# A change to a kernel

A Trainium2 kernel in raw Bass. Each change is traced through the code before it is run; then its result is given, and at the end why.

## The inputs

From the reference program:

~~~python
D_MODEL = 1024
BATCH = 1
SEQ = 1024
DEPTH = 1
ATTN_HEADS = 8
ATTN_KV_HEADS = 2
ATTN_HEAD_DIM = 64
WINDOW = 128
ATTN_BLOCK = 128
NUM_BUCKETS = 32
MAX_DISTANCE = 128
GLA_HEADS = 4
GLA_DK = 64
GLA_DV = 128
GLA_GATE_RANK = 16
GLA_GATE_NORM = 16.0
GLA_CHUNK = 64
D_FF = 4 * D_MODEL
EPS = 1e-6
N_MOD = 6
ATTN_Q = ATTN_HEADS * ATTN_HEAD_DIM
ATTN_KV = ATTN_KV_HEADS * ATTN_HEAD_DIM
GLA_K = GLA_HEADS * GLA_DK
GLA_V = GLA_HEADS * GLA_DV
SPLIT_SIZES = (ATTN_Q, ATTN_KV, ATTN_KV, GLA_K, GLA_K, GLA_V, GLA_V, GLA_GATE_RANK)
SPLIT_POINTS = tuple(int(s) for s in np.cumsum(SPLIT_SIZES)[:-1])
D_IN = int(sum(SPLIT_SIZES))
D_MIX = ATTN_Q + GLA_V
kernel_name = "hybrid_swa_gla_adaln_layer"
_drawn_inputs = setup_inputs
def setup_inputs(seed: int = 0) -> dict:
    key = jax.random.key(seed)
    ks = jax.random.split(key, 14)
    nrm = jax.random.normal
    f32 = jnp.float32
    return {
        "x": nrm(ks[0], (BATCH, SEQ, D_MODEL), f32),
        "c": nrm(ks[1], (BATCH, D_MODEL), f32),
        "w_ada": nrm(ks[2], (DEPTH, D_MODEL, N_MOD * D_MODEL), f32) * (0.5 * D_MODEL ** -0.5),
        "b_ada": nrm(ks[3], (DEPTH, N_MOD * D_MODEL), f32) * 0.01,
        "w_in": nrm(ks[4], (DEPTH, D_MODEL, D_IN), f32) * D_MODEL ** -0.5,
        "w_gate_up": nrm(ks[5], (DEPTH, GLA_GATE_RANK, GLA_K), f32) * GLA_GATE_RANK ** -0.5,
        "b_gate": nrm(ks[6], (DEPTH, GLA_K), f32) * 0.1,
        "gla_norm_g": 1.0 + 0.01 * nrm(ks[7], (DEPTH, GLA_DV), f32),
        "attn_sinks": nrm(ks[8], (DEPTH, ATTN_HEADS), f32) * 0.5,
        "rel_bias": nrm(ks[9], (NUM_BUCKETS, ATTN_HEADS), f32) * 0.5,
        "w_out": nrm(ks[10], (DEPTH, D_MIX, D_MODEL), f32) * D_MIX ** -0.5,
        "w_mlp_in": nrm(ks[11], (DEPTH, D_MODEL, D_FF), f32) * D_MODEL ** -0.5,
        "w_mlp_out": nrm(ks[12], (DEPTH, D_FF, D_MODEL), f32) * D_FF ** -0.5,
        "final_norm_g": 1.0 + 0.01 * nrm(ks[13], (D_MODEL,), f32),
    }
def setup_inputs(seed=0):
    import zlib
    import numpy as np
    out = dict(_drawn_inputs(seed))
    spreads = {}
    factors = {'b_ada': 3.586,
     'b_gate': 7.848,
     'gla_norm_g': 8.0,
     'attn_sinks': 8.0,
     'rel_bias': 3.143,
     'final_norm_g': 5.525}
    for name, (base, spread) in spreads.items():
        noise = np.random.default_rng([zlib.crc32(name.encode()), seed]).standard_normal(out[name].shape)
        drawn = base * np.exp(spread * noise) if base else spread * noise
        out[name] = __import__('jax').numpy.asarray(drawn.astype(out[name].dtype))
    for name, factor in factors.items():
        out[name] = (out[name] * factor).astype(out[name].dtype)
    return out
~~~

## The kernel

This version passes the check below. Parts that the changes do not touch are left out, as marked.

~~~python
import numpy as np
import concourse.bass as bass
from concourse import mybir
from concourse.alu_op_type import AluOpType as ALU
F32 = mybir.dt.float32
F32R = mybir.dt.float32r
I32 = mybir.dt.int32
ACT = mybir.ActivationFunctionType
AX = mybir.AxisListType
ds = bass.ds
P = 128
D = 1024
T = 1024
KT = D // P
NT = T // P
HALF = 512
HEADS = 8
DH = 64
BUCKETS = 32
MAX_DISTANCE = 128
GLA_HEADS = 4
DK = 64
DV = 128
CHUNK = 64
RANK = 16
GATE_NORM = 16.0
EPS = 1e-6
FF = 4096
GROUP = 512
NG = FF // GROUP
NCH = T // CHUNK
Q0, K0, V0, QG0, KG0, VG0, GO0, Z0 = 0, 512, 640, 768, 1024, 1280, 1792, 2304
SLOT = 2048
LOWEST = -3.0e38
KIB = 1024
DGE_SCRATCH = 2048
SLOT_F, SLOT_T, SLOT_O, SLOT_M = 0, 5, 9, 13
G_N1 = 0
G_F = G_N1 + 16
G_N1_HALVES = (G_N1, G_N1 + 10)
G_F_FIRST = (G_N1 + 8, G_N1 + 18)
G_Z = G_F + 20
G_V = G_Z + 2
G_G = G_V + 2
G_T = G_G + 4
G_O = G_T + 16
G_N2 = G_O + 32
G_M = G_N2 + 16
G_N2_HALVES = (G_N2, G_N2 + 10)
G_M_FIRST = (G_N2 + 8, G_N2 + 18)
SLOT_LAST = SLOT_M + 4 * NG - 1
def bucket_of(dist):
    max_exact = BUCKETS // 2
    d = np.maximum(dist, 0)
    large = max_exact + (np.log(np.maximum(d, max_exact) / max_exact)
                         / np.log(MAX_DISTANCE / max_exact) * (BUCKETS - max_exact)).astype(np.int32)
    return np.where(d < max_exact, d, np.minimum(large, BUCKETS - 1)).astype(np.int32)
def constants():
    onehot = np.zeros((BUCKETS + 1, 384), np.float32)
    dist = 255 - np.arange(384)
    valid = (dist >= 0) & (dist < P)
    onehot[np.where(valid, bucket_of(dist), BUCKETS), np.arange(384)] = 1.0
    j, i = np.arange(P)[:, None], np.arange(P)[None, :]
    tri = ((j <= i) & (j // CHUNK == i // CHUNK)).astype(np.float32)
    return {"identity": np.eye(P, dtype=np.float32), "reversal": np.eye(P, dtype=np.float32)[::-1].copy(), "bucket_onehot": onehot, "chunk_causal": tri}
class Chain:
    def __init__(self, eng, sem):
        self.eng, self.sem, self.count, self.turn, self.per_turn = eng, sem, 0, None, 0
    def link(self, instruction):
        instruction.then_inc(self.sem, 1)
        self.count += 1
        if self.turn is None:
            self.eng.wait_ge(self.sem, self.count)
        else:
            self.eng.wait_ge(self.sem, self.turn * self.per_turn + self.count)
    def enter(self, turn, per_turn):
        self.turn, self.per_turn, self.start = turn, per_turn, self.count
    def leave(self, turns):
        assert self.count - self.start == self.per_turn, (self.count, self.start, self.per_turn)
        self.count = self.start + turns * self.per_turn
        self.turn = None
def build(nc, x, c, w_ada, b_ada, w_in, w_gate_up, b_gate, gla_norm_g, attn_sinks, rel_bias,
# ... lines 83 to 90 left out
    bias_rows = nc.dram_tensor("bias_rows", [HEADS, 384], F32, kind="Internal")
    base = DGE_SCRATCH + 128
    def at(kib, name, shape, dt=F32):
        return nc.alloc_sbuf_tensor_at(name, [P, *shape], dt, offset=base + int(kib * KIB))
    act_hi = at(0, "act_hi", [KT, T], F32R)
    act_lo = at(32, "act_lo", [KT, T], F32R)
    ada_w_first = at(0, "ada_w_first", [2 * KT, D])
    x_in = at(64, "x_in", [NT, D])
    x_nrm = at(96, "x_nrm", [NT, D])
    q_t = at(64, "q_t", [4, T])
    k_t = at(80, "k_t", [P + T])
    v_tok = at(84.5, "v_tok", [NT + 1, P])
    gq_t = at(89, "gq_t", [2, T])
# ... lines 104 to 115 left out
    prob = at(134, "prob", [HEADS, 2 * P])
# ... lines 117 to 120 left out
    bias = at(146, "bias", [HEADS, 2 * P])
# ... lines 122 to 144 left out
    def vec(n):
        taken[0] += n
        return small[:, taken[0] - n:taken[0]]
    c_in, c_exp, cond = vec(KT), vec(KT), vec(KT)
    ada_col = vec(6 * KT)
# ... lines 150 to 159 left out
    bank = [nc.alloc_psum_tensor(f"bank{i}", [P, 512], F32) for i in range(8)]
    def sem(name):
        return nc.alloc_semaphore(name)
# ... lines 163 to 165 left out
    s_zeros = sem("mask_and_state_zeros")
# ... lines 167 to 175 left out
    s_gated, s_hi, s_lo = (sem(n) for n in ("raw_gated", "slot_hi", "slot_lo"))
    s_full, s_free = sem("psum_full"), sem("psum_free")
# ... lines 178 to 182 left out
    s_act = sem("act_stage")
# ... lines 184 to 186 left out
    s_sg_e, s_sg, s_sg_full = sem("silu_exp"), sem("silu_ready"), sem("g_out_full")
    s_sc_full, s_sc_free, s_nm, s_exp, s_pn = (
        sem(n) for n in ("scores_full", "scores_read", "neg_max", "exps", "probs_ready"))
    s_pt_full, s_pt_a, s_pt_v = sem("probs_t_full"), sem("probs_t_by_scalar"), sem("probs_t_by_vector")
# ... lines 191 to 200 left out
    s_vch, s_sch, s_pool = sem("vector_own"), sem("scalar_own"), sem("pool_own")
# ... lines 202 to 207 left out
    LAND = 64
    block = nc.Block()
    with block:
# ... lines 211 to 213 left out
            def ada_first(part):
                for j in range(KT // 2):
                    sp.dma_start(ada_w_first[:, part * KT + 2 * j:part * KT + 2 * j + 2, :],
                                 w_ada_d[:, 2 * j:2 * j + 2, part * D:(part + 1) * D])\
                        .then_inc(s_ada_first[part * KT // 2 + j], 16)
            def fill(s, par, sources):
                if not isinstance(s, int) or s >= 2:
                    sp.wait_ge(s_lo, s - 1)
                for dst, src in sources(par):
                    sp.dma_start(dst, src).then_inc(s_raw[par], 16)
            def raw_k(par):
                return raw[:, par, :].rearrange("p (k c) -> p k c", k=KT)
            def q_columns(s):
                return lambda par: [(raw_k(par)[:, :, m * P + g * DH:m * P + g * DH + DH],
                                     w_in_d[:, :, Q0 + g * 256 + (2 * s + m) * DH:Q0 + g * 256 + (2 * s + m) * DH + DH])
                                    for m in range(2) for g in range(2)]
            def columns(w, c0, width=256):
                return lambda par: [(raw_k(par)[:, 2 * j:2 * j + 2, :], w[:, 2 * j:2 * j + 2, ds(c0, width)])
                                    for j in range(4)]
# ... lines 233 to 248 left out
            def out_rows(c0):
                def parts(par):
                    r = raw_k(par)
                    yield r[0:DH, 0:4, :], w_out_d[0:256, c0:c0 + 256].rearrange("(t p) n -> p t n", p=DH)
                    yield r[DH:P, 0:4, :], w_out_d[256:512, c0:c0 + 256].rearrange("(t p) n -> p t n", p=DH)
                    for j in range(2):
                        yield (r[:, 4 + 2 * j:6 + 2 * j, :],
                               w_out_d[512 + 256 * j:768 + 256 * j, c0:c0 + 256].rearrange("(t p) n -> p t n", p=P))
                return parts
            def down_rows(g, half):
                def parts(par):
                    for j in range(4):
                        yield (raw[:, par, j * 512:(j + 1) * 512],
                               w_down_d[ds(g * GROUP + j * P, P), half * 512:half * 512 + 512])
                return parts
# ... lines 264 to 282 left out
            def pair(g):
                for half in range(2):
                    fill(SLOT_M + 2 + 4 * g + half, (SLOT_M + half) % 2,
                         columns(w_up_d, (g + 1) * GROUP + 256 * half))
                for half in range(2):
                    fill(SLOT_M + 4 + 4 * g + half, (SLOT_M + half) % 2, down_rows(g, half))
# ... lines 289 to 300 left out
        def _(pool):
            pool.memset(ones[:, :], 1.0).then_inc(s_set, 1)
            pool.wait_ge(s_set, 1)
            pool.memset(rel_ext[BUCKETS:BUCKETS + 1, :], LOWEST).then_inc(s_set, 1)
            for part in range(2, 6):
                if part in gate_rows:
                    if part == 5:
                        pool.wait_ge(s_ada_sum, 1)
                    pool.dma_start(ada_b[0:1, :], b_ada[0:1, part * D:(part + 1) * D]).then_inc(s_ada_b, 16)
                if part == 2:
                    pool.wait_ge(s_x[NT - 1], 16)
                for k in range(KT):
                    j = (part - 2) * KT + k
                    if j >= 4:
                        pool.wait_ge(s_ada_used, 2 * KT + j - 3)
                    pool.dma_start(ada_w[:, j % 4, :], w_ada_d[:, k, part * D:(part + 1) * D])\
                        .then_inc(s_ada_w[j % 4], 16)
                if part == 2:
                    pool.wait_ge(s_rows, 1)
                    pool.dma_start(bias_rows.ap(), rows_sb).then_inc(s_rows_out, 16)
            pool.wait_ge(s_ada_used, 6 * KT)
            pool.dma_start(w_gate[0:RANK, :], w_gate_up[0]).then_inc(s_wg, 16)
            with nc.allow_non_contiguous_dma(reason="128 gains, one a partition"):
                pool.dma_start(gain_col, gla_norm_g[0].rearrange("(p a) -> p a", a=1)).then_inc(s_gn, 16)
            pool.wait_ge(s_gate_v, 10)
            pool.memset(a_mask[:, :, :], 0.0).then_inc(s_zeros, 1)
            pool.memset(state_a[:, :, :], 0.0).then_inc(s_zeros, 1)
            for n in range(NT):
                pool.wait_ge(s_g_copy, n + 1)
                pool.tensor_scalar(g_low[:, :], g_copy[:, :], -1.0, 0.0, ALU.mult, ALU.max).then_inc(s_pool, 1)
                pool.wait_ge(s_pool, n + 1)
                pool.wait_ge(s_sg_e, n + 1)
                pool.tensor_tensor(silu_g[:, :], silu_g[:, :], g_low[:, :], ALU.add).then_inc(s_sg_sum, 1)
                pool.wait_ge(s_sigmoid, n + 1)
                pool.tensor_tensor(silu_g[:, :], g_copy[:, :], silu_g[:, :], ALU.mult).then_inc(s_sg, 1)
        @block.tensor
        def _(pe):
            def act(part):
                return act_lo if part else act_hi
            def wsl(part, par):
                return (w_lo if part else w_hi)[:, par, :]
            def stationary_half(par, half, g, turned=None):
                for m in range(2):
                    if not isinstance(g, int) or g + m >= 4:
                        pe.wait_ge(s_free, g + m - 3)
                    n = 0
                    for k in range(KT):
                        if turned is not None and m == 0:
                            pe.wait_ge(s_free, turned + k)
                        for a, b in ((0, 0), (0, 1), (1, 0)):
                            w = wsl(a, par)[:, k * 256 + m * P:k * 256 + m * P + P]
# ... lines 352 to 356 left out
            def stationary_weights(s, par, g):
                pe.wait_ge(s_lo, s + 1)
                for half in range(2):
                    stationary_half(par, half, g + 2 * half)
# ... lines 361 to 377 left out
            def tok_act(a, k, t):
                return act(a)[:, k, t * P:(t + 1) * P]
# ... lines 380 to 398 left out
            def turn_half(src, half, g, nrm):
                pe.wait_ge(s_nrm, nrm)
                for k in range(KT):
                    if g + k >= 4:
                        pe.wait_ge(s_free, g + k - 3)
                    for t in range(4):
                        mm = pe.transpose(bank[(g + k) % 4][:, t * P:(t + 1) * P],
                                          src[:, 4 * half + t, k * P:(k + 1) * P], ident[:, :])
                    mm.then_inc(s_full, 1)
            def turn_and_first_slot(src, norms, halves, first, s, par):
                for half in range(2):
                    turn_half(src, half, halves[half], norms + half + 1)
                    if half == 0:
                        pe.wait_ge(s_lo, s + 1)
                    stationary_half(par, half, first[half], halves[half] + 1)
# ... lines 414 to 461 left out
            def tok(n):
                return slice(n * P, (n + 1) * P)
# ... lines 464 to 476 left out
            def attend(n):
                for g in range(2):
                    pe.wait_ge(s_pt_a, 2 * n + g + 1)
                    pe.wait_ge(s_pt_v, 2 * n + g + 1)
                for g in range(2):
                    for kb in range(2):
                        mm = pe.matmul(bank[2][g * DH:(g + 1) * DH, :], v_tok[:, n + kb, g * DH:(g + 1) * DH],
                                       prob_t[:, g, kb, :], start=(kb == 0), stop=(kb == 1))
                mm.then_inc(s_oa_full, 1)
            def out_turned(n):
                pe.wait_ge(s_og, n + 1)
                for h in range(GLA_HEADS):
                    mm = pe.transpose(bank[4][:, h * P:(h + 1) * P], gla_out[:, h, :], ident[:, :])
                mm.then_inc(s_gt_full, 1)
# ... lines 491 to 515 left out
                for tt in range(2):
                    mm = pe.transpose(bank[6][:, tt * P:(tt + 1) * P], gks_t[:, tt, tok(n)], ident[:, :])
                mm.then_inc(s_ks_full, 1)
            def out_cols(h, rows):
                return bank[(6, 4)[h % 2]][rows, h // 2 * P:(h // 2 + 1) * P]
            def g_out(n, part):
                if part == 0:
                    if n == 0:
                        pe.wait_ge(s_lo, SLOT_T + 4)
                    else:
                        pe.wait_ge(s_pt_v, 2 * n)
                i = 0
                for k in range(KT):
                    for a, b in ((0, 0), (0, 1), (1, 0)):
                        mm = pe.matmul(bank[3][:, part * 256:part * 256 + 256], tok_act(a, k, n),
                                       wsl(b, (SLOT_T + part) % 2)[:, k * 256:(k + 1) * 256],
                                       start=(i == 0), stop=(i == 3 * KT - 1))
                        i += 1
                mm.then_inc(s_sg_full, 1)
            def gla_out_of(n):
                pe.wait_ge(s_at, n + 1)
# ... lines 537 to 551 left out
                for ch, state in enumerate((state_a, state_b)):
                    if ch == 1:
                        pe.wait_ge(s_st_b, n + 1)
                    elif n > 0:
                        pe.wait_ge(s_st_a, n)
                    else:
                        pe.wait_ge(s_zeros, 2)
                    for h in range(GLA_HEADS):
                        r = slice((h % 2) * DK, (h % 2) * DK + DK)
                        mm = pe.matmul(out_cols(h, slice(ch * CHUNK, (ch + 1) * CHUNK)),
                                       gq_t[r, h // 2, n * P + ch * CHUNK:n * P + (ch + 1) * CHUNK], state[r, h // 2, :],
                                       start=False, stop=True, skip_group_check=True)
                mm.then_inc(s_go_full, 1)
            pe.wait_ge(s_free, G_O)
            pe.wait_ge(s_gate_v, 10)
            front(0, 0, first=True)
# ... lines 568 to 595 left out
            def hidden(buf):
                return lambda a, k, t: (hid_lo if a else hid_hi)[:, buf, k, t * P:(t + 1) * P]
            def up(g, s, base_group):
                for half in range(2):
                    stationary_weights(s + half, (SLOT_M + half) % 2, base_group + 4 * half)
            def down(g_buf, s, base_group):
                for half in range(2):
                    moving_weights(s + half, (SLOT_M + half) % 2, base_group + 8 * half, range(NT),
                                   hidden(g_buf), GROUP // P, 512)
            def pair(g, buf):
                up(g + 1, SLOT_M + 2 + 4 * g, G_M + 8 + 24 * g)
                down(buf, SLOT_M + 4 + 4 * g, G_M + 16 + 24 * g)
# ... lines 608 to 614 left out
        def _(v):
            own = Chain(v, s_vch)
            def gate_slot(s, par, row, kt, width):
                o = raw[:, par, :].rearrange("p (k c) -> p k c", k=kt)
                v.tensor_tensor(o, o, row.unsqueeze(1).broadcast_to([P, kt, width]), ALU.mult).then_inc(s_gated, 1)
            def gate_out_slot(s, par, row):
                o = raw[:, par, :].rearrange("p (k c) -> p k c", k=KT)
                rows = row.unsqueeze(1).broadcast_to([P, KT // 2, 256])
                v.tensor_tensor(o[:, 0:KT // 2], o[:, 0:KT // 2], rows, ALU.mult)
                v.scalar_tensor_tensor(o[:, KT // 2:KT], o[:, KT // 2:KT], gain_col, rows, ALU.mult, ALU.mult)\
                    .then_inc(s_gated, 1)
            def split_lo(s, par):
                v.wait_ge(s_hi, s + 1)
                v.tensor_tensor(w_lo[:, par, :], raw[:, par, :], w_hi[:, par, :], ALU.subtract).then_inc(s_lo, 1)
            def landed(par, count):
                v.wait_ge(s_raw[par], count)
            def full(g):
                v.wait_ge(s_full, g + 1)
            def newton(y, vv, t):
                own.link(v.tensor_tensor(t, y, y, ALU.mult))
                own.link(v.tensor_tensor(t, t, vv, ALU.mult))
                own.link(v.tensor_scalar(t, t, -0.5, 1.5, ALU.mult, ALU.add))
                own.link(v.tensor_tensor(y, y, t, ALU.mult))
            def ada_part(part):
# ... lines 639 to 658 left out
                if part in gate_rows:
                    v.wait_ge(s_ada_used, (part + 1) * KT)
                    v.wait_ge(s_ada_b, 16 if part == 2 else 32)
                    v.tensor_tensor(acc[0:1, :], acc[0:1, :], ada_b[0:1, :], ALU.add).then_inc(s_ada_sum, 1)
            def ada_column(part, nth):
                v.wait_ge(s_ada_full, nth)
                v.scalar_tensor_tensor(ada_col[:, part * KT:(part + 1) * KT], bank[4][:, part * KT:(part + 1) * KT],
                                       1.0 if part in (1, 4) else 0.0, b_col[:, part * KT:(part + 1) * KT],
                                       ALU.add, ALU.add).then_inc(s_ada_col, 1)
            def norm_var(half, norms):
                cols = slice(4 * half, 4 * half + 4)
                v.wait_ge(s_sq, norms + half + 1)
                v.tensor_scalar(var[:, cols], ssq[:, cols], 1.0 / D, EPS, ALU.mult, ALU.add).then_inc(s_var, 1)
            def norm_scale(src, dst, half, norms):
                cols = slice(4 * half, 4 * half + 4)
                v.wait_ge(s_root, norms + half + 1)
                newton(rstd[:, cols], var[:, cols], newt[:, cols])
                for t in range(4 * half, 4 * half + 4):
                    ins = v.tensor_scalar(dst[:, t, :], src[:, t, :], rstd[:, t:t + 1], None, ALU.mult)
                ins.then_inc(s_nrm, 1)
            def norm_lo(half, k, g, stages):
                v.wait_ge(s_act, stages + k + 1)
                v.tensor_tensor(act_lo[:, k, half * HALF:(half + 1) * HALF], bank[(g + k) % 4][:, :],
                                act_hi[:, k, half * HALF:(half + 1) * HALF], ALU.subtract).then_inc(s_free, 1)
            v.wait_ge(s_c_exp, 1)
            own.link(v.tensor_scalar(c_exp, c_exp, 1.0, None, ALU.add))
            own.link(v.reciprocal(c_exp, c_exp))
            own.link(v.tensor_tensor(cond, c_in, c_exp, ALU.mult))
            ada_part(0)
            split_lo(0, 0)
# ... lines 689 to 698 left out
            def features(s, half, g):
                for m in range(2):
                    full(g + m)
                    if s == 3:
                        dst = (k_t[:, P + half * HALF:P + (half + 1) * HALF] if m == 0 else
                               gks_t[:, 0, half * HALF:(half + 1) * HALF])
                    else:
                        buf, tile = dests[s][m]
                        dst = buf[:, tile, half * HALF:(half + 1) * HALF]
                    v.tensor_copy(dst, bank[2 * half + m][:, :]).then_inc(s_free, 1)
            for k in range(KT):
                norm_lo(0, k, G_N1_HALVES[0], 0)
                if k == 2:
                    norm_var(1, 0)
            norm_scale(x_in, x_nrm, 1, 0)
            split_lo(1, 1)
            v.wait_ge(s_rows_full, 1)
            v.tensor_copy(rows_sb, bank[7][0:HEADS, 0:384]).then_inc(s_rows, 1)
            v.wait_ge(s_nrm, 2)
            features(0, 0, G_F_FIRST[0])
            for k in range(KT):
                norm_lo(1, k, G_N1_HALVES[1], KT)
            features(0, 1, G_F_FIRST[1])
            split_lo(2, 0)
            v.memset(v_tok[:, 0, :], 0.0)
            ada_part(2)
            for s in range(1, 5):
                if s == 1:
                    v.wait_ge(s_zhi, 1)
                    v.tensor_tensor(z_lo[:, :, :], z_raw[:, :, :], z_hi[:, :, :], ALU.subtract).then_inc(s_zlo, 1)
                for half in range(2):
                    features(s, half, G_F + 4 * s + 2 * half)
# ... lines 731 to 735 left out
            for half in range(2):
                full(G_Z + half)
                v.tensor_copy(z_t[0:RANK, half * HALF:(half + 1) * HALF], bank[half][0:RANK, :]).then_inc(s_free, 1)
            for half in range(2):
                full(G_V + half)
                v.tensor_copy(v_tok[:, 1 + 4 * half:5 + 4 * half, :], bank[2 + half][:, :].rearrange("p (t d) -> p t d", t=4))\
                    .then_inc(s_free, 1)
            v.wait_ge(s_sink, 32)
            for tt in range(2):
# ... lines 745 to 752 left out
            def gates():
# ... lines 754 to 770 left out
                for tt in range(2):
# ... lines 772 to 776 left out
                    v.tensor_tensor(c3, cum_last3[:, tt, :].unsqueeze(2).broadcast_to([P, NCH, CHUNK]), c3,
                                    ALU.subtract).then_inc(s_gate_v, 1)
                    yield
                    v.wait_ge(s_gate_s, 2 + 3 * tt + 3)
                    v.tensor_tensor(gks_t[:, tt, :], gk_t[:, tt, :], tmp_a[:, :], ALU.mult).then_inc(s_gate_v, 1)
                    v.tensor_tensor(gk_t[:, tt, :], gk_t[:, tt, :], tmp_b[:, :], ALU.mult).then_inc(s_gate_v, 1)
            gate_steps = gates()
            next(gate_steps)
            for s in range(2):
                for t in range(NT):
                    full(G_T + 8 * s + t)
                    src = bank[t % 4][:, 0:256]
                    v.tensor_copy(gv_tok[:, t, 256 * s:256 * s + 256], src).then_inc(s_free, 1)
                    next(gate_steps, None)
                split_lo(s + SLOT_T + 2, (s + SLOT_T) % 2)
            for _ in gate_steps:
                pass
            v.wait_ge(s_free, G_O)
            v.wait_ge(s_bias_read, 1)
            v.wait_ge(s_zeros, 2)
            v.wait_ge(s_lo, SLOT_O)
            def turned(n, g):
                v.wait_ge(s_pt_full, 4 * n + 2 * g + 2)
                v.tensor_copy(prob_t[:, g, 1, :], bank[3][:, :]).then_inc(s_pt_v, 1)
            def scores(n, g, first=False):
                for j in range(2):
                    hp = 2 * g + j
                    v.wait_ge(s_sc_full, 4 * n + hp + 1)
                    if not first and j == 0:
                        v.wait_ge(s_pt_full, 4 * (n - 1) + 2 * g + 2)
                    lo = P if first else 0
                    v.scalar_tensor_tensor(prob[:, 2 * hp:2 * hp + 2, lo:256],
                                           bank[hp % 2][:, :].rearrange("p (h k) -> p h k", h=2)[:, :, lo:256],
                                           DH ** -0.5, bias[:, 2 * hp:2 * hp + 2, lo:256], ALU.mult, ALU.add)\
                        .then_inc(s_sc_free, 1)
                h = slice(4 * g, 4 * g + 4)
                v.wait_ge(s_sc_free, 4 * n + 2 * g + 2)
                own.link(v.tensor_reduce(mx[:, h], prob[:, h, :], AX.X, ALU.max))
                own.link(v.scalar_tensor_tensor(nm[:, h], mx[:, h], -1.0, n_sink[:, h], ALU.mult, ALU.min))
                v.tensor_tensor(sd[:, h], nm[:, h], n_sink[:, h], ALU.subtract).then_inc(s_nm, 1)
            def normalise(n, g):
                h = slice(4 * g, 4 * g + 4)
                v.wait_ge(s_exp, 2 * n + g + 1)
                own.link(v.tensor_tensor(den[:, h], rs[:, h], es[:, h], ALU.add))
                own.link(v.reciprocal(den[:, h], den[:, h]))
                for i in range(4 * g, 4 * g + 4):
                    ins = v.tensor_scalar(prob[:, i, :], prob[:, i, :], den[:, i:i + 1], None, ALU.mult)
                ins.then_inc(s_pn, 1)
            def mix(lo4, hi4, b, wait, count, done):
                v.wait_ge(wait, count)
                v.tensor_tensor(lo4, b[:, :].rearrange("p (t q) -> p t q", t=4), hi4, ALU.subtract).then_inc(done, 1)
            def gla_mask(n):
                for hh in range(2):
                    ins = v.copy_predicated(a_mask[:, hh:GLA_HEADS:2, :],
                                            tri[:, :].bitcast(I32).unsqueeze(1).broadcast_to([P, 2, P]),
                                            bank[(5, 7)[hh]][:, 0:2 * P].rearrange("p (h q) -> p h q", h=2))
                ins.then_inc(s_at, 1)
            def gla_state_b(n):
                v.wait_ge(s_ds_full, n + 1)
                for tt in range(2):
                    ins = v.scalar_tensor_tensor(state_b[:, tt, :], state_a[:, tt, :], dec(n, 0, tt),
                                                 bank[5][:, tt * P:(tt + 1) * P], ALU.mult, ALU.add)
                ins.then_inc(s_st_b, 1)
            def dec(n, ch, tt):
                return decay[:, ds(tt * NCH + 2 * n + ch, 1)]
            def gla_next_state(n):
                v.wait_ge(s_gsq, n + 1)
                v.tensor_scalar(gvar, gss, 1.0 / DV, EPS, ALU.mult, ALU.add).then_inc(s_gvar, 1)
                v.wait_ge(s_st_b, n + 1)
                for tt in range(2):
                    ins = v.scalar_tensor_tensor(state_a[:, tt, :], state_b[:, tt, :], dec(n, 1, tt),
                                                 bank[7][:, tt * P:(tt + 1) * P], ALU.mult, ALU.add)
                ins.then_inc(s_st_a, 1)
            def gla_finish(n):
                v.wait_ge(s_sg, n + 1)
                v.wait_ge(s_grt, n + 1)
                newton(grs, gvar, gnt)
                for h in range(GLA_HEADS):
                    ins = v.scalar_tensor_tensor(gla_out[:, h, :], bank[(6, 4)[h % 2]][:, h // 2 * P:(h // 2 + 1) * P],
                                                 grs[:, h:h + 1], silu_g[:, h * DV:(h + 1) * DV], ALU.mult, ALU.mult)
                ins.then_inc(s_og, 1)
            def mix_attn(n):
                mix(act_lo[:, 0:4, ds(n * P, P)], act_hi[:, 0:4, ds(n * P, P)], bank[2], s_oa_hi, n + 1, s_oa_lo)
            def mix_gla(n):
                mix(act_lo[:, 4:8, ds(n * P, P)], act_hi[:, 4:8, ds(n * P, P)], bank[4], s_gt_hi, n + 1, s_gt_lo)
            own.link(v.memset(prob[:, :, 0:P], LOWEST))
            scores(0, 0, first=True)
            scores(0, 1, first=True)
            v.wait_ge(s_at_full, 1)
            gla_mask(0)
            normalise(0, 0)
            gla_state_b(0)
            normalise(0, 1)
            landed(SLOT_O % 2, LAND * (SLOT_O // 2 + 1))
            v.wait_ge(s_gate_copied, 1)
            v.wait_ge(s_gn, 16)
            gate_out_slot(SLOT_O, SLOT_O % 2, gate1[:, 0:256])
            LINKS = 12
# ... lines 875 to 887 left out
                normalise(n, 1)
                gla_state_b(n)
                own.leave(NT - 1)
            turned(NT - 1, 0)
            turned(NT - 1, 1)
            gla_next_state(NT - 1)
            gla_finish(NT - 1)
            mix_attn(NT - 1)
            mix_gla(NT - 1)
            split_lo(SLOT_O, SLOT_O % 2)
            def gated_out_slot(i):
                so = SLOT_O + i
                landed(so % 2, LAND * (so // 2 + 1))
                gate_out_slot(so, so % 2, gate1[:, 256 * i:256 * (i + 1)])
                split_lo(so, so % 2)
            for s in range(4):
                for t in range(NT):
                    full(G_O + 8 * s + t)
                    if s == 0 and t % 4 == 0:
                        v.wait_ge(s_x1[t // 4], 64)
                    d = x1[:, t, 256 * s:256 * s + 256]
                    v.tensor_tensor(d, bank[t % 4][:, 0:256], d, ALU.add).then_inc(s_free, 1)
                    if s == 0 and t == 3:
                        gated_out_slot(1)
                    if s == 3 and t == 5:
                        norm_var(0, 2)
                    if s == 3 and t == 6:
                        norm_scale(x1, x1_nrm, 0, 2)
                if s < 2:
                    gated_out_slot(s + 2)
                elif s == 2:
                    split_lo(SLOT_M, SLOT_M % 2)
            def up_lo(g, buf, stage, tiles=range(8)):
                for i in tiles:
                    slot, half, m = i // 4, (i // 2) % 2, i % 2
                    v.wait_ge(s_act, stage + i + 1)
                    cols = slice(half * HALF, (half + 1) * HALF)
                    v.tensor_tensor(hid_lo[:, buf, 2 * slot + m, cols], bank[i % 4][:, :],
                                    hid_hi[:, buf, 2 * slot + m, cols], ALU.subtract).then_inc(s_free, 1)
                    if i == 3:
                        yield 0
                yield 1
            for k in range(KT):
                norm_lo(0, k, G_N2_HALVES[0], 16)
                if k == 2:
                    norm_var(1, 2)
            norm_scale(x1, x1_nrm, 1, 2)
            split_lo(SLOT_M + 1, (SLOT_M + 1) % 2)
            next(up_lo(0, 0, 24, range(0, 2)))
            for k in range(KT):
                norm_lo(1, k, G_N2_HALVES[1], 26)
            next(up_lo(0, 0, 32, range(2, 4)))
            def split_gated(s, par, half):
                landed(par, LAND * (s // 2 + 1) if isinstance(s, int) else s * (LAND // 2) + (LAND if par == 0 else LAND // 2))
                gate_slot(s, par, gate2[:, half * 512:half * 512 + 512], GROUP // P, 512)
            p0, p1 = SLOT_M % 2, (SLOT_M + 1) % 2
            def down_add(g, half, last=False):
                for t in range(NT):
                    full(g + t)
                    d = x1[:, t, half * 512:(half + 1) * 512]
                    v.tensor_tensor(d, bank[t % 4][:, :], d, ALU.add).then_inc(s_free, 1)
                    if t == 3:
                        yield 0
                yield 1
# ... lines 952 to 985 left out
            def final_var(t):
                v.wait_ge(s_sq, 4 + t + 1)
                v.tensor_scalar(var[:, t:t + 1], ssq[:, t:t + 1], 1.0 / D, EPS, ALU.mult, ALU.add).then_inc(s_var, 1)
            def final_scale(t):
                v.wait_ge(s_root, 4 + t + 1)
                newton(rstd[:, t:t + 1], var[:, t:t + 1], newt[:, t:t + 1])
                v.scalar_tensor_tensor(x1[:, t, :], x1[:, t, :], rstd[:, t:t + 1], gate1[:, :], ALU.mult, ALU.mult)\
                    .then_inc(s_fin, 1)
# ... lines 994 to 1003 left out
        def _(a):
            a.preload_act_table_set("natural_log_exp_and_others")
            own = Chain(a, s_sch)
            def split_hi(s, par, used, gated=None):
                if gated is not None:
                    a.wait_ge(s_gated, gated)
                else:
                    count = (LAND * (s // 2 + 1) if isinstance(s, int)
                             else s * (LAND // 2) + (LAND if par == 0 else LAND // 2))
                    a.wait_ge(s_raw[par], count)
                if used is not None:
                    a.wait_ge(s_full, used)
                a.activation(w_hi[:, par, :], raw[:, par, :], ACT.Copy).then_inc(s_hi, 1)
            def root(y, vv, t):
                own.link(a.activation(t, vv, ACT.Ln))
                return a.activation(y, t, ACT.Exp, scale=-0.5)
            def squares(src, dst, half, ready):
                for t in range(4 * half, 4 * half + 4):
                    a.wait_ge(*ready(t))
                    ins = a.activation(dst[:, t, :], src[:, t, :], ACT.Square, accum_out=ssq[:, t:t + 1])
                ins.then_inc(s_sq, 1)
            def norm_root(half, norms):
                a.wait_ge(s_var, norms + half + 1)
                root(rstd[:, 4 * half:4 * half + 4], var[:, 4 * half:4 * half + 4], lnv[:, 4 * half:4 * half + 4])\
                    .then_inc(s_root, 1)
            def norm_hi(half, k, g, shift, scale):
                b = bank[(g + k) % 4][:, :]
                a.wait_ge(s_full, g + k + 1)
                own.link(a.activation(b, b, ACT.Identity, bias=ada_col[:, shift * KT + k:shift * KT + k + 1],
                                      scale=ada_col[:, scale * KT + k:scale * KT + k + 1]))
                a.activation(act_hi[:, k, half * HALF:(half + 1) * HALF], b, ACT.Copy).then_inc(s_act, 1)
            a.wait_ge(s_c, 16)
            a.activation(c_exp, c_in, ACT.Exp, scale=-1.0).then_inc(s_c_exp, 1)
            split_hi(0, 0, None)
            squares(x_in, x_nrm, 0, lambda t: (s_x[t], 16))
            norm_root(0, 0)
            squares(x_in, x_nrm, 1, lambda t: (s_x[t], 16))
# ... lines 1041 to 1048 left out
            a.wait_ge(s_z_raw, 16)
            a.activation(z_hi[:, :, :], z_raw[:, :, :], ACT.Copy).then_inc(s_zhi, 1)
            def gate_copy(row, nth):
                a.wait_ge(s_gate_full, nth)
                for h in range(2):
                    ins = a.activation(row[:, h * 512:(h + 1) * 512], bank[5 + h][:, :], ACT.Copy)
                ins.then_inc(s_gate_copied, 1)
# ... lines 1056 to 1061 left out
            for tt in range(2):
                a.wait_ge(s_gate_v, 2 * tt + 1)
                own.link(a.activation(tmp_a[:, :], tmp_a[:, :], ACT.Exp))
                a.activation(tmp_a[:, :], tmp_a[:, :], ACT.Ln, bias=ones[:, 0:1]).then_inc(s_gate_s, 1)
            a.wait_ge(s_gate_v, 4)
            own.link(a.activation(decay3, cum[:, :, CHUNK - 1:T:CHUNK], ACT.Exp, scale=1.0 / GATE_NORM))
            for tt in range(2):
                if tt == 1:
                    a.wait_ge(s_gate_v, 7)
                a.activation(tmp_a[:, :], cum[:, tt, :], ACT.Exp, scale=1.0 / GATE_NORM).then_inc(s_gate_s, 1)
                a.activation(tmp_b[:, :], cum[:, tt, :], ACT.Exp, scale=-1.0 / GATE_NORM).then_inc(s_gate_s, 1)
                if tt == 0:
                    split_hi(SLOT_T + 2, SLOT_T % 2, G_T + 8)
                a.wait_ge(s_gate_v, 5 + 3 * tt)
                a.activation(tmp_a[:, :], cum[:, tt, :], ACT.Exp, scale=1.0 / GATE_NORM).then_inc(s_gate_s, 1)
            a.wait_ge(s_gate_v, 10)
            for i in range(4):
                ins = a.activation(bias[:, 2 * i:2 * i + 2, :], bank[4 + i][:, :].rearrange("p (h k) -> p h k", h=2),
                                   ACT.Copy)
            ins.then_inc(s_bias_read, 1)
            split_hi(SLOT_T + 3, (SLOT_T + 1) % 2, G_T + 16)
            def turned(n, g):
                a.wait_ge(s_pt_full, 4 * n + 2 * g + 1)
                a.activation(prob_t[:, g, 0, :], bank[2][:, :], ACT.Copy).then_inc(s_pt_a, 1)
            def exps(n, g):
                a.wait_ge(s_nm, 2 * n + g + 1)
                for h in range(4 * g, 4 * g + 4):
                    a.activation(prob[:, h, :], prob[:, h, :], ACT.Exp, bias=nm[:, h:h + 1], accum_out=rs[:, h:h + 1])
                a.activation(es[:, 4 * g:4 * g + 4], sd[:, 4 * g:4 * g + 4], ACT.Exp).then_inc(s_exp, 1)
            def keys(n):
                a.wait_ge(s_ks_full, n + 1)
                a.activation(gks_tok[:, :], bank[6][:, 0:2 * P], ACT.Copy).then_inc(s_ks, 1)
            def mix_hi(tiles, n, b, wait, done):
                a.wait_ge(wait, n + 1)
                a.activation(act_hi[:, tiles, ds(n * P, P)], b[:, :].rearrange("p (t q) -> p t q", t=4), ACT.Copy)\
                    .then_inc(done, 1)
            def gla_squares(n):
                a.wait_ge(s_go_full, n + 1)
                for h in range(GLA_HEADS):
                    ins = a.activation(gla_out[:, h, :], bank[(6, 4)[h % 2]][:, h // 2 * P:(h // 2 + 1) * P], ACT.Square, accum_out=gss[:, h:h + 1])
                ins.then_inc(s_gsq, 1)
            def silu_exp(n):
                a.wait_ge(s_sg_full, 2 * n + 2)
                if not isinstance(n, int):
                    a.wait_ge(s_og, n)
                a.activation(g_copy[:, :], bank[3][:, :], ACT.Copy).then_inc(s_g_copy, 1)
                own.link(a.activation(silu_g[:, :], bank[3][:, :], ACT.Abs))
                own.link(a.activation(silu_g[:, :], silu_g[:, :], ACT.Exp, scale=-1.0))
                a.activation(silu_g[:, :], silu_g[:, :], ACT.Ln, bias=ones[:, 0:1]).then_inc(s_sg_e, 1)
            def sigmoid(n):
                a.wait_ge(s_sg_sum, n + 1)
                a.activation(silu_g[:, :], silu_g[:, :], ACT.Exp, scale=-1.0).then_inc(s_sigmoid, 1)
            def gla_root(n):
                a.wait_ge(s_gvar, n + 1)
                root(grs, gvar, gln).then_inc(s_grt, 1)
# ... lines 1117 to 1128 left out
                mix_hi(slice(0, 4), n - 1, bank[2], s_oa_full, s_oa_hi)
                exps(n, 1)
                mix_hi(slice(4, 8), n - 1, bank[4], s_gt_full, s_gt_hi)
                keys(n)
                silu_exp(n)
                own.leave(NT - 1)
            turned(NT - 1, 0)
            turned(NT - 1, 1)
            gla_squares(NT - 1)
            sigmoid(NT - 1)
            gla_root(NT - 1)
            mix_hi(slice(0, 4), NT - 1, bank[2], s_oa_full, s_oa_hi)
            mix_hi(slice(4, 8), NT - 1, bank[4], s_gt_full, s_gt_hi)
            a.wait_ge(s_sg_full, 2 * NT)
            split_hi(SLOT_O, SLOT_O % 2, None, gated=1)
            split_hi(SLOT_O + 1, (SLOT_O + 1) % 2, None, gated=2)
            split_hi(SLOT_O + 2, SLOT_O % 2, G_O + 8, gated=3)
            split_hi(SLOT_O + 3, (SLOT_O + 1) % 2, G_O + 16, gated=4)
            split_hi(SLOT_M, SLOT_M % 2, G_O + 24)
            def whole(t):
                return s_free, G_O + 24 + t + 1
            squares(x1, x1_nrm, 0, whole)
# ... lines 1151 to 1153 left out
            def up_hi(base_group, buf, tiles):
                for i in tiles:
                    slot, half, m = i // 4, (i // 2) % 2, i % 2
                    b = bank[i % 4][:, :]
                    a.wait_ge(s_full, base_group + i + 1)
                    own.link(a.activation(b, b, ACT.Relu))
                    own.link(a.activation(b, b, ACT.Square))
                    a.activation(hid_hi[:, buf, 2 * slot + m, half * HALF:(half + 1) * HALF], b, ACT.Copy)\
                        .then_inc(s_act, 1)
            def group_turn(g, buf, last):
                s = SLOT_M + 2 + 4 * g
                base_group = G_M + 8 + 24 * g
                gated = 4 + 2 * g
                up_hi(base_group, buf, range(0, 4))
                split_hi(s + 2, p0, base_group + 4, gated=gated + 1)
                up_hi(base_group, buf, range(4, 8))
                split_hi(s + 3, p1, base_group + 8, gated=gated + 2)
                split_hi(s + 4, p0, base_group + 16, gated=gated + 3 if last else None)
                split_hi(s + 5, p1, base_group + 24, gated=gated + 4 if last else None)
# ... lines 1173 to 1198 left out
_INS = ["x", "c", "w_ada", "b_ada", "w_in", "w_gate_up", "b_gate", "gla_norm_g", "attn_sinks", "rel_bias",
        "w_out", "w_mlp_in", "w_mlp_out", "final_norm_g"]
def kernel(**inputs):
# ... lines 1202 to 1207 left out
    for name, a in given.items():
        arrays[f"in_{name}"] = a
        args.append(nc.dram_tensor(f"in_{name}", a.shape, F32, kind="ExternalInput").ap())
    args.append(nc.dram_tensor("out", (1, T, D), F32, kind="ExternalOutput").ap())
# ... lines 1212 to 1215 left out
~~~

## The check

Each version is built for the chip and then run in the instruction-level simulator with its race detector on. The run must end, and the outputs must be finite and agree with the reference within bounds. A version can fail by a data race, a semaphore race, a deadlock, NaN or inf, wrong values, a read of memory that it has not written, or a refusal by the build. The simulator fills memory that was never written with NaN and refuses most reads of bytes that still belong to an earlier tile.

## Change 1, to the kernel above

~~~diff
--- before.py
+++ after.py
@@ -94,6 +94,7 @@
         return nc.alloc_sbuf_tensor_at(name, [P, *shape], dt, offset=base + int(kib * KIB))
     act_hi = at(0, "act_hi", [KT, T], F32R)
     act_lo = at(32, "act_lo", [KT, T], F32R)
+    act_full = at(32, "act_full", [KT, T])
     ada_w_first = at(0, "ada_w_first", [2 * KT, D])
     x_in = at(64, "x_in", [NT, D])
     x_nrm = at(96, "x_nrm", [NT, D])
@@ -676,10 +677,16 @@
                 for t in range(4 * half, 4 * half + 4):
                     ins = v.tensor_scalar(dst[:, t, :], src[:, t, :], rstd[:, t:t + 1], None, ALU.mult)
                 ins.then_inc(s_nrm, 1)
-            def norm_lo(half, k, g, stages):
+            def norm_lo(half, k, g, stages, shift, scale):
+                cols = slice(half * HALF, (half + 1) * HALF)
+                whole = bank[(g + k) % 4][:, :]
+                if k % 2 == 1:
+                    full(g + k)
+                    whole = act_full[:, k, cols]
+                    own.link(v.tensor_scalar(whole, bank[(g + k) % 4][:, :], ada_col[:, scale * KT + k:scale * KT + k + 1],
+                                             ada_col[:, shift * KT + k:shift * KT + k + 1], ALU.mult, ALU.add))
                 v.wait_ge(s_act, stages + k + 1)
-                v.tensor_tensor(act_lo[:, k, half * HALF:(half + 1) * HALF], bank[(g + k) % 4][:, :],
-                                act_hi[:, k, half * HALF:(half + 1) * HALF], ALU.subtract).then_inc(s_free, 1)
+                v.tensor_tensor(act_lo[:, k, cols], whole, act_hi[:, k, cols], ALU.subtract).then_inc(s_free, 1)
             v.wait_ge(s_c_exp, 1)
             own.link(v.tensor_scalar(c_exp, c_exp, 1.0, None, ALU.add))
             own.link(v.reciprocal(c_exp, c_exp))
@@ -707,7 +714,7 @@
                         dst = buf[:, tile, half * HALF:(half + 1) * HALF]
                     v.tensor_copy(dst, bank[2 * half + m][:, :]).then_inc(s_free, 1)
             for k in range(KT):
-                norm_lo(0, k, G_N1_HALVES[0], 0)
+                norm_lo(0, k, G_N1_HALVES[0], 0, 0, 1)
                 if k == 2:
                     norm_var(1, 0)
             norm_scale(x_in, x_nrm, 1, 0)
@@ -717,7 +724,7 @@
             v.wait_ge(s_nrm, 2)
             features(0, 0, G_F_FIRST[0])
             for k in range(KT):
-                norm_lo(1, k, G_N1_HALVES[1], KT)
+                norm_lo(1, k, G_N1_HALVES[1], KT, 0, 1)
             features(0, 1, G_F_FIRST[1])
             split_lo(2, 0)
             v.memset(v_tok[:, 0, :], 0.0)
@@ -891,10 +898,10 @@
             turned(NT - 1, 0)
             turned(NT - 1, 1)
             gla_next_state(NT - 1)
+            split_lo(SLOT_O, SLOT_O % 2)
             gla_finish(NT - 1)
             mix_attn(NT - 1)
             mix_gla(NT - 1)
-            split_lo(SLOT_O, SLOT_O % 2)
             def gated_out_slot(i):
                 so = SLOT_O + i
                 landed(so % 2, LAND * (so // 2 + 1))
@@ -909,9 +916,9 @@
                     v.tensor_tensor(d, bank[t % 4][:, 0:256], d, ALU.add).then_inc(s_free, 1)
                     if s == 0 and t == 3:
                         gated_out_slot(1)
+                    if s == 3 and t == 4:
+                        norm_var(0, 2)
                     if s == 3 and t == 5:
-                        norm_var(0, 2)
-                    if s == 3 and t == 6:
                         norm_scale(x1, x1_nrm, 0, 2)
                 if s < 2:
                     gated_out_slot(s + 2)
@@ -928,14 +935,14 @@
                         yield 0
                 yield 1
             for k in range(KT):
-                norm_lo(0, k, G_N2_HALVES[0], 16)
+                norm_lo(0, k, G_N2_HALVES[0], 16, 3, 4)
                 if k == 2:
                     norm_var(1, 2)
             norm_scale(x1, x1_nrm, 1, 2)
             split_lo(SLOT_M + 1, (SLOT_M + 1) % 2)
             next(up_lo(0, 0, 24, range(0, 2)))
             for k in range(KT):
-                norm_lo(1, k, G_N2_HALVES[1], 26)
+                norm_lo(1, k, G_N2_HALVES[1], 26, 3, 4)
             next(up_lo(0, 0, 32, range(2, 4)))
             def split_gated(s, par, half):
                 landed(par, LAND * (s // 2 + 1) if isinstance(s, int) else s * (LAND // 2) + (LAND if par == 0 else LAND // 2))
@@ -1029,9 +1036,14 @@
             def norm_hi(half, k, g, shift, scale):
                 b = bank[(g + k) % 4][:, :]
                 a.wait_ge(s_full, g + k + 1)
-                own.link(a.activation(b, b, ACT.Identity, bias=ada_col[:, shift * KT + k:shift * KT + k + 1],
-                                      scale=ada_col[:, scale * KT + k:scale * KT + k + 1]))
-                a.activation(act_hi[:, k, half * HALF:(half + 1) * HALF], b, ACT.Copy).then_inc(s_act, 1)
+                hi = act_hi[:, k, half * HALF:(half + 1) * HALF]
+                affine = dict(bias=ada_col[:, shift * KT + k:shift * KT + k + 1],
+                              scale=ada_col[:, scale * KT + k:scale * KT + k + 1])
+                if k % 2 == 0:
+                    own.link(a.activation(b, b, ACT.Identity, **affine))
+                    a.activation(hi, b, ACT.Copy).then_inc(s_act, 1)
+                else:
+                    a.activation(hi, b, ACT.Identity, **affine).then_inc(s_act, 1)
             a.wait_ge(s_c, 16)
             a.activation(c_exp, c_in, ACT.Exp, scale=-1.0).then_inc(s_c_exp, 1)
             split_hi(0, 0, None)
@@ -1132,6 +1144,8 @@
                 keys(n)
                 silu_exp(n)
                 own.leave(NT - 1)
+            a.wait_ge(s_sg_full, 2 * NT)
+            split_hi(SLOT_O, SLOT_O % 2, None, gated=1)
             turned(NT - 1, 0)
             turned(NT - 1, 1)
             gla_squares(NT - 1)
@@ -1139,8 +1153,6 @@
             gla_root(NT - 1)
             mix_hi(slice(0, 4), NT - 1, bank[2], s_oa_full, s_oa_hi)
             mix_hi(slice(4, 8), NT - 1, bank[4], s_gt_full, s_gt_hi)
-            a.wait_ge(s_sg_full, 2 * NT)
-            split_hi(SLOT_O, SLOT_O % 2, None, gated=1)
             split_hi(SLOT_O + 1, (SLOT_O + 1) % 2, None, gated=2)
             split_hi(SLOT_O + 2, SLOT_O % 2, G_O + 8, gated=3)
             split_hi(SLOT_O + 3, (SLOT_O + 1) % 2, G_O + 16, gated=4)
~~~

### Trace

1. The diff, in order.
- `act_full` is a plain F32 view at 32 KiB, the same bytes as `act_lo`.
- `norm_lo` gains `shift, scale`. For odd k, Vector computes the affine from `bank[(g + k) % 4]` into `act_full`, then subtracts `act_hi` into `act_lo`.
- Four call sites pass (0, 1) or (3, 4).
- Vector's `split_lo(SLOT_O)` moves ahead of `gla_finish(NT - 1)`.
- `norm_var(0, 2)` and `norm_scale(x1, ...)` move one tile earlier, to t = 4 and t = 5.
- `norm_hi` uses one activation for odd k instead of an in-place affine and a copy.
- Scalar's `split_hi(SLOT_O)` and its `s_sg_full` wait move ahead of `turned(NT - 1, 0)`.

2. Are the `act_full` bytes ready and free? The tile is [8, 1024] fp32, 32 KiB, so it covers exactly 32 to 64 KiB and takes no new space. Each odd k writes `act_full[:, k, cols]`, and `own.link` waits for that write before it is read as `whole`. The subtract then writes the same addresses as `act_lo`, element for element. The last writer is still an F32R-output `tensor_tensor`, so the matmul operand keeps its producer.

3. Can the new write land earlier than the old one and hit a reader? It now precedes the `s_act` wait. At N1, `ada_w_first` shared the bytes; k = 0 still takes the old path and waits for `s_act >= 1`, and it wrote `act_lo` there before. The lines of `ada_part` that consume those weights are left out, but `s_act` and `full` both lie downstream of the norm and ada work. At N2 the out-projection reads `act_lo`. `full(g + k)` waits on a transpose that PE issues after those matmuls, and the Trainium skill's TensorE page says MATMULs start and complete in program order. Half 1 writes columns 512 to 1023 while `stationary_half` for half 0 reads columns 0 to 511. The byte ranges are disjoint.

4. Does Vector have `ada_col`? It writes the columns itself, through `ada_column`. k = 1 comes after the k = 0 wait on `s_act`, and Scalar has by then used `ada_col` for k = 0. Linked Newton steps also lie on the Vector queue. Parts 3 and 4 precede N2 by the whole attention loop. Scale index `scale * KT + k` matches `ada_column`, where part 1 or 4 gets the added 1.0. Both pointer scalars are fp32, with one PSUM input and SBUF output: legal.

5. Does odd k read the untouched bank? For k = 1 in half 0, g = 0: both engines wait for `s_full >= 2` and read bank 1. Scalar no longer writes `b`, so Vector sees the raw transpose. `hi` is the rounded affine from Scalar, `whole` the affine from Vector; a difference of a rounding goes into `lo`, so hi + lo still equals Vector's value. Even k (k = 0, 2, 6) keeps the in-place write and the `s_act` wait. k = 7 reads bank 3 after `s_full >= 8`.

6. When is an odd bank released? Vector waits for `s_act >= stages + k + 1` before the subtract that increments `s_free`. So Scalar's read has ended and Vector's own read is linked before PE can overwrite the bank. Counts of `s_act` and `s_free` are unchanged: one each per k.

7. Do the two reads in step 5 collide? Nothing orders Scalar's read of bank 1 against Vector's: both start from `s_full`. The Trainium skill's PSUM page says a ScalarE read and a VectorE read of one bank and quadrant at once raise the collision error on the chip. That is a real hardware hazard. The check is the simulator's race detector, and no write is involved here; two reads commute as data, so no stored value depends on their order. Whether the detector reports pairs of reads is not shown by any printed line. This remains the main risk.

8. Chain counts. Vector's new links are made with `turn` None, outside the loops, so `count` simply rises by one each. Scalar makes one fewer link per odd k. `enter` takes the current count as its start, and the per-turn number covers only loop bodies, which are unchanged.

9. `split_hi(SLOT_O)` earlier. Slot 9 is parity 1, as is slot 7 that `g_out` reads. The wait `s_sg_full >= 16` moves with it, and `silu_exp(7)` has already met it inside the loop. `s_gated >= 1` comes from `gate_out_slot` before Vector's loop, so neither wait depends on the tail. No cycle forms.

10. `split_lo(SLOT_O)` earlier. It waits for `s_hi >= 10`, which Scalar gives before its tail; PE's last reads of `w_lo` ended by the same `s_sg_full`. SP may now refill slot 11 sooner, but `s_lo >= 10` still follows both reads of `raw[:, 1]`. `s_lo` no longer implies `mix_gla(NT - 1)`. `s_oa_lo` and `s_gt_lo` exist for that; PE's use of them in the out-projection, and SP's guard on loading `x1`, lie in omitted lines. The printed lines show no reader depending on the old order.

11. Norm moves. At t = 4 the adds up to `s_free = G_O + 29` are issued; the squares need at most `G_O + 28`. Scalar then sends `s_sq = 3`, Vector `s_var`, Scalar `s_root = 3`, all before t = 5 asks for it. PE's later tiles do not wait on norm work, and `s_nrm` is only raised earlier.

12. Weighing. Arithmetic, slots and counts close. The riskiest new access is Vector's `tensor_scalar` read of an odd bank beside Scalar's read; `v.wait_ge(s_act, stages + k + 1)` before the `s_free` increment closes it for data, though not for a same-cycle bank clash. The order that `s_lo` no longer carries is second. The forecast is a pass, with a data race (a bank conflict) as the likeliest failure.

Verdict before the run: it passes the check (chance of passing: 62 in 100).

### Result

The version failed with a data race.

~~~text
PsumBankConflict: PSUM bank conflict (core 0): DVE READ(bank1) and the earlier Activation READ(bank1) both use PSUM bank 1, partitions 0-31, and nothing orders them: the earlier instruction is Activation instruction #15 and engine DVE is only synchronized with Activation instructions through #14.
Prior Instruction I-6363 : ACT Activation wait:S[psum_full]>=2 out=[dt.float32r@act_hi_49_set+1024:[[8192, 128], [1, 512]]] in=[dt.float32@bank1_set:[[512, 128], [1, 512]], dt.float32@small_97_set+25:[[400, 128], [1, 1]], dt.float32@small_97_set+33:[[400, 128], [1, 1]], 0] func=ActivationFunctionType.Identity  update:S[act_stage]++1
Current Instruction I-5064 : DVE TensorScalarPtr wait:S[psum_full]>=2 out=[dt.float32@act_full_51_set+1024:[[8192, 128], [1, 512]]] in=[dt.float32@bank1_set:[[512, 128], [1, 512]], dt.float32@small_97_set+33:[[400, 128], [1, 1]], dt.float32@small_97_set+25:[[400, 128], [1, 1]]] op0=AluOpType.mult reverse0=False op1=AluOpType.add reverse1=False apply_transpose=False is_tensor_scalar_addr=False is_scalar_tensor_tensor=False is_tensor_tensor_scan=False negate_second_output=False  update:S[vector_own]++1
~~~

## Trying a fix

Step 7 found this fault. Scalar's `norm_hi` read (instruction #15) and the Vector read of bank 1 both wait only for `psum_full` 2, while Vector knows Scalar through #14. The reads need an order; the existing `s_act` wait supplies it if it precedes Vector's read, for every odd k.

~~~diff
--- before.py
+++ after.py
@@ -681,10 +681,9 @@
                 cols = slice(half * HALF, (half + 1) * HALF)
                 whole = bank[(g + k) % 4][:, :]
+                v.wait_ge(s_act, stages + k + 1)
                 if k % 2 == 1:
-                    full(g + k)
                     whole = act_full[:, k, cols]
                     own.link(v.tensor_scalar(whole, bank[(g + k) % 4][:, :], ada_col[:, scale * KT + k:scale * KT + k + 1],
                                              ada_col[:, shift * KT + k:shift * KT + k + 1], ALU.mult, ALU.add))
-                v.wait_ge(s_act, stages + k + 1)
                 v.tensor_tensor(act_lo[:, k, cols], whole, act_hi[:, k, cols], ALU.subtract).then_inc(s_free, 1)
             v.wait_ge(s_c_exp, 1)
~~~

Scalar raises `s_act` with the activation that reads the odd bank, so Vector's read now follows it; Scalar's own `s_full` wait carries the order after the transposes. No semaphore count or byte range changes, and no cycle forms, since Scalar's stage k needs nothing from Vector's stage k. The remaining risk is a second fault hidden behind this one: the earlier `split_lo(SLOT_O)`, whose `s_lo` no longer covers `mix_gla(NT - 1)` for readers in left-out lines. That risk is moderate. Chance of passing: 75 in 100.

The patched version passed the check.

The pass confirms that the order of the two reads was all that the check objected to, and that the change's other hunks, the earlier `split_lo(SLOT_O)` among them, run clean together; none was tested alone. The patch cures the fault. It gives up only the overlap of the two reads of an odd bank; Scalar keeps its single activation. The patched version was not run on a chip.

## Why change 1 failed

The deciding rule is that two engines may not access one PSUM bank and quadrant at the same time, reads against reads included. It comes from the Trainium skill's PSUM page, and the check enforces the same rule. Before the change, the `s_act` wait preceded Vector's only read of the bank.

The failed version could go wrong on a chip too: colliding readers mostly get wrong data by that page's measurements.

The trace in hindsight. Step 7 had the pair and kept it as "the main risk", and step 12 named a bank conflict as the likeliest failure, but both played it down to a forecast of a pass. Step 7 cited the rule, then argued that "two reads commute as data, so no stored value depends on their order". That leaned on the check treating a PSUM conflict as an ordinary data race, which step 7 granted no printed line shows, and it contradicts the page cited, by which colliding reads return wrong data. The unordered pair was readable in the code: `full(g + k)` and Scalar's `a.wait_ge(s_full, g + k + 1)` are the same wait, and the `s_act` wait stood below Vector's read.

Step 6 is right about releasing the bank but says nothing of its first read. Step 12 repeats the error with "closes it for data", though it rightly grants that the wait does not close "a same-cycle bank clash". Step 5's list of even k leaves out k = 4, which changes nothing. The order that step 12 ranked second, the earlier `split_lo(SLOT_O)` of step 10, was no fault to the check: the patched version keeps it and passed.

To carry over. When a change lets two engines access one PSUM bank and quadrant, check that some wait orders the two accesses, whichever comes first; two reads conflict there as a read and a write do, and a shared wait for the producer's semaphore does not order them.
